# A change to a kernel

A Trainium2 kernel in raw Bass. Each change is traced through the code before it is run; then its result is given, and at the end why.

## The inputs

From the reference program:

~~~python
D_MODEL = 1024
BATCH = 1
SEQ = 512
DEPTH = 2
GRID_W = 64
CTX_LEN = 256
HEAD_DIM = 64
ROPE_THETA = 10000.0
Q_BLOCK = 128
MLA_HEADS = 8
MLA_Q_RANK = 256
MLA_KV_RANK = 128
MLA_NOPE = 64
MLA_ROPE = 32
MLA_V = 64
SWA_HEADS = 8
SWA_KV_HEADS = 2
SWA_GROUP = SWA_HEADS // SWA_KV_HEADS
WINDOW = 128
DIFF_HEADS = D_MODEL // (2 * HEAD_DIM)
D_FF = 2816
ALPHA = (2 * DEPTH) ** 0.25
BETA = (8 * DEPTH) ** -0.25
LN_EPS = 1e-5
RMS_EPS = 1e-6
NEG_INF = -1e30
N_EVEN = (DEPTH + 1) // 2
N_ODD = DEPTH // 2
EVEN_Q_SIZES = (MLA_Q_RANK, SWA_HEADS * HEAD_DIM)
EVEN_KV_SIZES = (MLA_KV_RANK, MLA_ROPE, SWA_KV_HEADS * HEAD_DIM, SWA_KV_HEADS * HEAD_DIM)
EVEN_Q_COLS = sum(EVEN_Q_SIZES)
EVEN_IN = EVEN_Q_COLS + sum(EVEN_KV_SIZES)
EVEN_OUT = MLA_HEADS * MLA_V + SWA_HEADS * HEAD_DIM
DIFF_QK_COLS = DIFF_HEADS * 2 * HEAD_DIM
ODD_IN = 3 * DIFF_QK_COLS
ODD_OUT = DIFF_HEADS * 2 * HEAD_DIM
DEPTH_2 = 1
SSM_WIDTH = D_MODEL // 2
SSM_GROUP = 16
SSM_STATE = 64
DT_MIN = 1e-3
def setup_inputs(seed=0):
    out = dict(first_inputs(seed))
    for name, value in second_inputs(seed + 1).items():
        if name != "x":
            out[name + "_2"] = value
    return out
def setup_inputs(seed=0):
    import zlib
    import numpy as np
    out = dict(_drawn_inputs(seed))
    spreads = {}
    factors = {'b_mod': 7.227,
     'ln1_g': 2.992,
     'ln1_b': 2.835,
     'ln2_g': 3.077,
     'ffn_conv_b': 8.0,
     'mla_q_norm': 8.0,
     'mla_w_qb': 5.814,
     'mla_kv_norm': 8.0,
     'swa_sink': 31.842,
     'diff_lam_q1': 8.0,
     'diff_lam_k1': 5.751,
     'diff_lam_q2': 38.0,
     'diff_lam_k2': 64.0,
     'diff_subln_g': 64.0,
     'mix_norm_g_2': 2.919,
     'ssm_lam_re_2': 200.0,
     'q_norm_g_2': 29.467,
     'k_norm_g_2': 30.691,
     'cmp_pe_2': 12.269,
     'ffn_norm_g_2': 13.573,
     'ln2_b': 4.091,
     'ssm_lam_im_2': 42.776,
     'ssm_b_re_2': 57.928,
     'ssm_b_im_2': 57.464,
     'ssm_c_re_2': 57.408,
     'ssm_c_im_2': 57.296,
     'ssm_log_dt_2': 44.368}
    for name, (base, spread) in spreads.items():
        noise = np.random.default_rng([zlib.crc32(name.encode()), seed]).standard_normal(out[name].shape)
        drawn = base * np.exp(spread * noise) if base else spread * noise
        out[name] = jnp.asarray(drawn.astype(out[name].dtype))
    for name, factor in factors.items():
        out[name] = (out[name] * factor).astype(out[name].dtype)
    return out
~~~

## The kernel

This version passes the check below. Parts that the changes do not touch are left out, as marked.

~~~python
import math
from contextlib import ExitStack
import numpy as np
import concourse.bass as bass
from concourse import mybir
F32 = mybir.dt.float32
F32R = mybir.dt.float32r
I32 = mybir.dt.int32
ALU = mybir.AluOpType
ACT = mybir.ActivationFunctionType
AX_X = mybir.AxisListType.X
P = 128
D = 1024
KD = D // P
S, L = 512, 256
T = S + L
# ... lines 17 to 19 left out
HD = 64
MLA_H, NOPE, ROPE = 8, 64, 32
MLA_D = NOPE + ROPE
SWA_H, KV_H = 8, 2
DIFF_H = 8
# ... lines 25 to 35 left out
W_RING = 4
# ... lines 37 to 39 left out
PS_RING = 4
# ... lines 41 to 67 left out
       + [("vg", c) for c in range(3)])
# ... lines 69 to 80 stand in the diff
    rest = IN2[4:-3]
# ... lines 82 to 106 left out
CONSTS = [("ident", 128), ("rot64", 128), ("rot32", 32), ("cos64", S), ("sin64", S),
# ... lines 108 to 110 left out
    at, out = 0, {}
# ... lines 112 to 116 left out
C_AT, C_N = columns(CONSTS)
def build(nc, io, known):
# ... lines 119 to 122 left out
    with ExitStack() as ctx:
        def sb(name, shape, dt=F32):
            return ctx.enter_context(nc.sbuf_tensor(name, shape, dt))
        X = sb("X", [P, KD, T])
# ... lines 127 to 130 left out
        Y = sb("Y", [P, Y_N])
        HS = nc.alloc_sbuf_tensor_at("HS", [P, H_N], F32R, offset=h_at)
# ... lines 133 to 135 left out
        C = sb("C", [P, C_N])
# ... lines 137 to 139 left out
        stat = sb("stat", [P, 128])
        MSUM = sb("MSUM", [P, 2, P])
# ... lines 142 to 148 stand in the diff
        def par(name, lo=0, n=None, rows=slice(0, P)):
            a, m = P_AT[name]
            return PR[rows, a + lo:a + lo + (m - lo if n is None else n)]
        def sem(name):
            return ctx.enter_context(nc.semaphore(name))
# ... lines 154 to 187 left out
        low_rank_squared = sem("low_rank_squared")
# ... lines 189 to 194 stand in the diff
        pool_step = sem("pool_step")
# ... lines 196 to 199 left out
        row_max = sem("row_max")
        rows_normalised = sem("rows_normalised")
# ... lines 202 to 206 left out
        ssm_out = sem("ssm_out")
# ... lines 208 to 215 stand in the diff
        def one(name, key=None):
            given[name] = given.get(name, 0) + 1
            known[name, key] = given[name]
# ... lines 219 to 230 stand in the diff
            return 16 * (w_index[key] // W_RING + 1)
        def w_last_job(key, *chunk):
            known["chunk", w_index[chunk]] = ("job", key)
# ... lines 234 to 237 left out
        def released(eng, c):
            how = known.get(("chunk", c), ("used", 0))
            if wplan[c][0] == "mod" and by_gpsimd(*wplan[c][1:]):
                eng.wait_ge(mod_summed, value("mod_summed", wplan[c]))
            elif how[0] == "job":
                eng.wait_ge(psum_filled[slot(how[1])], turn(how[1]))
            else:
                eng.wait_ge(weights_used, value("weights_used", how[1]))
# ... lines 246 to 255 left out
        def part(buf, at, *dims):
            n = int(np.prod(dims))
            v = buf[:, at:at + n]
            if len(dims) == 1:
                return v
            names = "abc"[:len(dims)]
            return v.rearrange(f"p ({' '.join(names)}) -> p {' '.join(names)}",
                               **dict(zip(names, dims)))
        HT2 = part(HS, 0, 2, KD, T)
        HS2 = part(HS, 0, 2, KD, S)
        QS = part(Y, 0, 4, T)
        KS = part(Y, 4 * T, KV_H, T)
# ... lines 268 to 275 stand in the diff
        ROT = part(Y, 24 * T, T)
        ROPE32 = part(Y, 25 * T, 2, S)
        QM = part(Y, 0, MLA_H, T)
# ... lines 279 to 285 stand in the diff
        HTMP = part(Y, 24 * T, 3, T)
# ... lines 287 to 289 left out
        P1 = part(Y, 16384, 4, T)
        PT1 = part(Y, 16384 + 4 * T, T)
        PT1B = part(H32, 0, T)
        OD = part(H32, 8192, DIFF_H, S)
# ... lines 294 to 315 left out
        HID = part(Y, 15872, 2, P)
# ... lines 317 to 327 left out
        ONS = part(YS, 16384, 2, 4, S)
# ... lines 329 to 333 left out
        def h_parts(n):
            return HT2 if n == T else HS2
# ... lines 336 to 353 stand in the diff
                     + [("kva",), ("kr",), ("ks", 0), ("ks", 1), ("vs",)])
        def head_done_at(i, lag):
            return (i - lag) // 4 if i >= lag and (i - lag) % 4 == 0 and (i - lag) // 4 < DIFF_H - 1 else None
        def key_tiles(u):
            kind, h, i = u
            if kind == "nsa":
                return [(j, "after" if j == i else None) for j in range(i + 1)]
            if i >= 4:
                return [(4, None), (5, None)]
            if kind in ("mla", "diff"):
# ... lines 364 to 369 stand in the diff
                if runs and runs[-1][1] + runs[-1][2] == j and c % 4:
                    runs[-1][2] += 1
                else:
                    runs.append([c, j, 1])
            return runs
        @block.sync
        def _(sp):
# ... lines 377 to 381 left out
            for c, key in enumerate(wplan):
                if c == W_RING:
                    sp.dma_start(C[:], io["consts"]).then_inc(consts_landed, 16)
                if c >= W_RING:
                    before = wplan[c - W_RING]
                    if before in s_index:
                        sp.wait_ge(weights_split, s_index[before] + 1)
# ... lines 389 to 393 left out
            for lo, hi in ((0, 4), (4, 7), (7, KD)):
                sp.wait_ge(psum_drained[slot(("down", 2, 1, hi - 1))], turn(("down", 2, 1, hi - 1)))
                sp.dma_start(io["out"][:, lo:hi, :], X[:, lo:hi, 0:S]).then_inc(out_stored, 16)
            sp.wait_ge(out_stored, 48)
        @block.tensor
        def _(pe):
            def mm(out, lhsT, rhs, first, last):
                return pe.matmul(out, lhsT, rhs, start=first, stop=last)
# ... lines 402 to 433 left out
            def token_major(key, chunk, src, tiles, n):
# ... lines 435 to 440 left out
                for t in tiles:
                    for k in range(KD):
                        x = [src[:, a, k, t * P:(t + 1) * P] for a in range(2)]
                        ins = products(ps[:, t * n:(t + 1) * n], x, (w[:, 0, k], w[:, 1, k]),
# ... lines 445 to 451 stand in the diff
                by_vector = early and m in EARLY_VECTOR
# ... lines 453 to 458 left out
                elif direct:
                    pe.wait_ge(weights_landed[w_slot(*chunk)], w_turn(*chunk))
# ... lines 461 to 467 stand in the diff
                    for s in range(2):
                        ins = mm(PS[slot(chunk)][:, s:s + 1], DSUM[:, EARLY_VECTOR.index(m), s, :],
# ... lines 470 to 519 left out
            def rotate(key, src, name="rot64", rows=slice(0, P)):
                take((key, "rot"))
                if turn((key, "rot")) > 1:
# ... lines 523 to 531 stand in the diff
                        ps = PS[slot((u, "scores", t))]
                        for c, j, n in score_runs(u):
                            q, k = score(u, t, j, n)
                            ins = mm(ps[:, c * P:(c + n) * P], q, k, True, True)
                        ins.then_inc(psum_filled[slot((u, "scores", t))], 1)
                def transposes(u, i):
                    pe.wait_ge(rows_normalised, value("rows_normalised", u))
                    take((u, "turned"))
                    if turn((u, "turned")) > 1:
                        pe.wait_ge(psum_drained[slot((u, "turned"))], turn((u, "turned")) - 1)
                    ps = PS[slot((u, "turned"))]
                    pbuf = rows_of(u, i)
                    for c in range(len(key_tiles(u))):
                        ins = pe.transpose(ps[:, c * P:(c + 1) * P], pbuf[:, c * P:(c + 1) * P],
                                           const("ident"))
                    ins.then_inc(psum_filled[slot((u, "turned"))], 1)
                def output(u, i):
                    pe.wait_ge(psum_drained[slot((u, "turned"))], turn((u, "turned")))
                    take((u, "out"))
                    if turn((u, "out")) > 1:
                        pe.wait_ge(psum_drained[slot((u, "out"))], turn((u, "out")) - 1)
# ... lines 553 to 571 stand in the diff
                n = T if rngs is ALL else S
# ... lines 573 to 636 left out
                pe.wait_ge(rope_done, value("rope_done", ("qs", m)))
# ... lines 638 to 654 stand in the diff
            for h in range(MLA_H):
                project(("qm", h), lambda k: wq[k][:, h * MLA_D:(h + 1) * MLA_D], 2,
                        lambda k, lo, n: QA[:, k, lo:lo + n], ALL, slice(0, MLA_D))
# ... lines 658 to 662 left out
            for h in range(MLA_H):
# ... lines 664 to 666 left out
                rotate(("qm", h), QM[64:96, h, 0:S], "rot32", slice(64, 96))
            for t in range(6):
                project(("vm", t), lambda k: KVA[:, t * P:(t + 1) * P], 1,
# ... lines 670 to 676 stand in the diff
            for h in range(MLA_H):
                pe.wait_ge(psum_drained[slot(("km", h))], turn(("km", h)))
            for t in range(6):
# ... lines 680 to 690 stand in the diff
            feed_forward(0, ALL)
            layer_norm("ln2_0", ("down", 0, 1), ALL)
            jobs = [("dq", m) for m in range(DIFF_H)] + [("dk", m) for m in range(DIFF_H)]
# ... lines 694 to 703 left out
            for g in range(2):
                for j in range(3):
                    take(("dv", g, j))
                    if turn(("dv", g, j)) > 1:
                        pe.wait_ge(psum_drained[slot(("dv", g, j))], turn(("dv", g, j)) - 1)
# ... lines 709 to 729 left out
            def diff_score(u, t, j, n):
                _, h, i = u
# ... lines 732 to 957 left out
        def _(act):
            def link(ins):
                n = steps["act_step"] = steps["act_step"] + 1
                ins.then_inc(act_step, 1)
                act.wait_ge(act_step, n)
# ... lines 963 to 971 left out
            def more_weights(chunk):
                for n in parts_due(steps["rounded"], chunk):
                    c = w_index[splits[n]]
                    act.wait_ge(weights_landed[c % W_RING], 16 * (c // W_RING + 1))
                    if n >= R_RING:
                        released(act, w_index[splits[n - R_RING]])
                    f = chunk_floats(splits[n])
                    act.activation(WS[:, n % R_RING, 0, 0:f], W[:, c % W_RING, 0:f], ACT.Copy)\
                        .then_inc(weights_rounded, 1)
                    steps["rounded"] = n + 1
            def round_input(key, k, src, dst):
                act.wait_ge(input_made, value("input_made", (key, k)))
                act.activation(dst, src, ACT.Copy).then_inc(input_rounded, one("input_rounded", (key, k)))
# ... lines 985 to 990 left out
            def layer_norm(key, n, then=None):
# ... lines 992 to 999 left out
                layer = int(key[-1])
                for k in range(KD):
                    act.wait_ge(normed, value("normed", (key, k)))
                    act.activation(X[:, k, 0:n], X[:, k, 0:n], ACT.Identity,
                                          bias=par(g, 8 * layer + k, 1)).then_inc(biased, one("biased", (key, k)))
# ... lines 1005 to 1012 left out
            def rms(key):
                root((key, "var"), R[:, 0:S], S, 1)
# ... lines 1015 to 1041 stand in the diff
                            act.wait_ge(psum_filled[slot((units[j - 2], "out"))], turn((units[j - 2], "out")))
                        copy_out((u, "turned"), turned_of(u, j)[:, 0:n], n=n)
            def feed_forward(f, n):
                for half, ms in halves():
# ... lines 1046 to 1049 left out
                    for m in ms:
# ... lines 1051 to 1055 left out
                        if f < 2:
                            act.activation(gc, ps[:, 0:n], ACT.Identity,
                                           scale=par("conv_w", f * 66 + 22 + m, 1),
                                           bias=par("conv_b", f * 22 + m, 1)).then_inc(gate_begun, one("gate_begun", (f, m)))
# ... lines 1060 to 1084 left out
            act.activation(silu_c[:].rearrange("p a b -> p (a b)"), par("c"), ACT.Silu).then_inc(condition_ready, one("condition_ready"))
# ... lines 1086 to 1091 left out
            for n, key in enumerate(EVEN_JOBS):
# ... lines 1093 to 1111 left out
                if 2 <= n < 10:
                    more_weights(("mod", 0, EARLY + n - 2))
                if n == 7:
# ... lines 1115 to 1121 stand in the diff
                copy_out(("km", h), KM[0:HD, h, :], slice(0, HD))
# ... lines 1123 to 1129 stand in the diff
            feed_forward(0, T)
            layer_norm("ln2_0", T, "diff")
# ... lines 1132 to 1137 left out
            for g in range(2):
                for c in range(3):
                    more_weights(("diff_in", 16 + 4 * g + c))
                for j in range(3):
                    key = ("dv", g, j)
                    act.wait_ge(psum_filled[slot(key)], turn(key))
                    act.activation(VD[:, 2 * j:2 * j + 2, g * S:(g + 1) * S],
                                   PS[slot(key)][:].rearrange("p (t c) -> p t c", t=2),
                                   ACT.Copy).then_inc(psum_drained[slot(key)], 1)
                more_weights(("diff_in", 19 + 4 * g))
            act.wait_ge(lambda_logs, value("lambda_logs"))
            act.activation(stat[:, 34:36], stat[:, 32:34], ACT.Exp).then_inc(lambda_exps, one("lambda_exps"))
            def square_head(h):
                last = (("diff", h, 3), "out")
                act.wait_ge(psum_drained[slot(last)], turn(last))
                act.activation(SQD, OD[:, h, :], ACT.Square).then_inc(head_squared, one("head_squared", h))
# ... lines 1154 to 1305 left out
            def link(ins):
                n = steps["pool_step"] = steps["pool_step"] + 1
                ins.then_inc(pool_step, 1)
                pool.wait_ge(pool_step, n)
# ... lines 1310 to 1378 left out
        def _(dve):
            def link(ins):
                n = steps["dve_step"] = steps["dve_step"] + 1
                ins.then_inc(dve_step, 1)
                dve.wait_ge(dve_step, n)
            tt, ts, stt = dve.tensor_tensor, dve.tensor_scalar, dve.scalar_tensor_tensor
            def modulation(layer, n):
                dve.wait_ge(psum_filled[slot(("mod", layer, n))], turn(("mod", layer, n)))
                ns = mod_streams(layer, n)
                ts(MOD[:, layer, n, 0:ns], PS[slot(("mod", layer, n))][:, 0:ns], par("b_mod", 48 * layer + n, 1),
                   None, ALU.add).then_inc(psum_drained[slot(("mod", layer, n))], 1)
                if n in (15, 39):
                    dve.wait_ge(psum_drained[slot(("mod", layer, n))], turn(("mod", layer, n)))
                    sc = MOD[:, layer, n - 7:n + 1, 0:ns]
                    link(ts(sc, sc, 1.0, None, ALU.add))
            def more_weights(chunk):
                for n in parts_due(steps["split"], chunk):
                    dve.wait_ge(weights_rounded, n + 1)
                    c, f = w_index[splits[n]], chunk_floats(splits[n])
                    tt(WS[:, n % R_RING, 1, 0:f], W[:, c % W_RING, 0:f],
                       WS[:, n % R_RING, 0, 0:f].bitcast(F32), ALU.subtract).then_inc(weights_split, 1)
                    steps["split"] = n + 1
# ... lines 1401 to 1447 left out
            def layer_norm(key, n, after):
                layer, g = int(key[-1]), key[:3] + "_g"
                dve.wait_ge(psum_drained[slot(({"ln1": ("mix%d" % layer,), "ln2": ("down", layer, 1)}[key[:3]]) + (KD - 1,))], turn(({"ln1": ("mix%d" % layer,), "ln2": ("down", layer, 1)}[key[:3]]) + (KD - 1,)))
# ... lines 1451 to 1470 left out
            def rms(key, g):
# ... lines 1472 to 1474 left out
                for k in range(KD + 1):
                    if 3 <= k < KD:
                        dve.wait_ge(input_ready, value("input_ready", (f, k - 3)))
                    if k < KD:
                        stt(HTMP[:, k % 3, 0:S], X2(k), par(g, k, 1), R[:, 0:S], ALU.mult, ALU.mult)\
# ... lines 1480 to 1538 stand in the diff
                n = T if rngs is ALL else S
                gate = None if f == 2 else lambda m, s: MOD[:, f, 40 + m, s:s + 1]
                for half, ms in halves():
                    def activation_rest(m):
                        dve.wait_ge(input_rounded, value("input_rounded", ("ff", f, m)))
                        a = a_parts(n)
                        tt(a[:, 1, m - ms[0], :], GC[:, m % 3, 0:n], a[:, 0, m - ms[0], :].bitcast(F32),
                           ALU.subtract).then_inc(activated, one("activated", (f, m)))
# ... lines 1547 to 1716 left out
            for n in range(11):
# ... lines 1718 to 1729 left out
                if n == 8:
                    dve.wait_ge(psum_drained[slot(("qa_ms",))], turn(("qa_ms",)))
                    link(dve.reciprocal(RST[:, 0, :], RST[:, 0, :]))
                    for m in range(2):
                        ins = stt(QA[:, m, :], QA[:, m, :], par("q_norm", m, 1), RST[:, 0, :], ALU.mult, ALU.mult)
                    ins.then_inc(low_rank_normed, one("low_rank_normed", 0))
                if n == 9:
# ... lines 1737 to 1759 stand in the diff
            layer_norm("ln2_0", T, (1, 0, "diff"))
            jobs = [("dq", m) for m in range(DIFF_H)] + [("dk", m) for m in range(DIFF_H)]
# ... lines 1762 to 1769 left out
            dve.wait_ge(lambda_exps, value("lambda_exps"))
# ... lines 1771 to 1777 stand in the diff
# ... lines 1778 to 1791 left out
            def in2(key):
# ... lines 1793 to 1798 left out
                elif what in ("kc", "vc"):
# ... lines 1800 to 1802 left out
                    for half in range(2):
                        rows = slice(64 * half, 64 * half + 64)
# ... lines 1805 to 1989 left out
    def cols(w, at, n=P):
# ... lines 1991 to 2053 left out
    for n, key in enumerate(plan):
# ... lines 2055 to 2060 left out
    def rows(v, n=1):
# ... lines 2062 to 2137 left out
    known = {}
    for _ in range(2):
# ... lines 2140 to 2147 left out
~~~

## The check

Each version is built for the chip and then run in the instruction-level simulator with its race detector on. The run must end, and the outputs must be finite and agree with the reference within bounds. A version can fail by a data race, a semaphore race, a deadlock, NaN or inf, wrong values, a read of memory that it has not written, or a refusal by the build. The simulator fills memory that was never written with NaN and refuses most reads of bytes that still belong to an earlier tile.

## Change 1, to the kernel above

~~~diff
--- before.py
+++ after.py
@@ -69,12 +69,17 @@
 EARLY = 2 * KD
 EARLY_VECTOR = (1, 3, 6, 9, 11, 14)
 SUMMED = EARLY + 9
+SUMMED_AT = (2, 5, 8, 11, 14, 16, 19, 22)
 def by_gpsimd(layer, n):
+    if layer == 0 and SUMMED <= n < 40:
+        return n % 2 == 1
     return n >= (SUMMED if layer == 0 else 16) or (n % 2 == 1 and (layer == 1 or n > EARLY))
 def mod0_at_unit(i):
-    return [SUMMED + i // 3] if i % 3 == 0 and SUMMED + i // 3 < 40 else []
+    if i in SUMMED_AT:
+        return [SUMMED + 2 * SUMMED_AT.index(i)] + [SUMMED + 2 * SUMMED_AT.index(i) + 1] * (i < SUMMED_AT[-1])
+    return []
 def mod0_at_mla_unit(i):
-    return [40 + i // 6] if i % 6 == 0 else []
+    return [40 + i // 3] if i % 3 == 2 else []
 def mod_streams(layer, n):
     return 1 if layer == 1 and n >= 16 else 2
 def keys_at_state_tile(i):
@@ -142,7 +147,10 @@
         MPROD = sb("MPROD", [P, 4, P])
         DECAY = sb("DECAY", [P, SSM_T])
         eps = sb("eps", [P, 3])
-        PS = [ctx.enter_context(nc.psum_tensor(f"PS{i}", [P, 1024], F32)) for i in range(PS_RING)]
+        PSA = ctx.enter_context(nc.psum_tensor("PSA", [P, PS_RING, 1024], F32))
+        PSF = PSA[:].rearrange("p a b -> p (a b)")
+        PS = [PSA[:, i, :] for i in range(PS_RING)] + [PSF[:, 3584:4096]]
+        PAIR_T = PSF[:, 2048:3584]
         def const(name, rows=slice(0, P)):
             a, n = C_AT[name]
             return C[rows, a:a + n]
@@ -189,6 +197,7 @@
         mixed = sem("mixed")
         normed = sem("normed")
         out_stored = sem("out_stored")
+        outputs_done = sem("outputs_done")
         params_landed = sem("params_landed")
         phasor_parts = sem("phasor_parts")
         phasors = sem("phasors")
@@ -208,8 +217,8 @@
         states_ready = sem("states_ready")
         x_landed = sem("x_landed")
         weights_used = sem("weights_used")
-        psum_filled = [sem(f"psum_filled{i}") for i in range(PS_RING)]
-        psum_drained = [sem(f"psum_drained{i}") for i in range(PS_RING)]
+        psum_filled = [sem(f"psum_filled{i}") for i in range(len(PS))]
+        psum_drained = [sem(f"psum_drained{i}") for i in range(len(PS))]
         weights_landed = [sem(f"weights_landed{i}") for i in range(W_RING)]
         steps = {"act_step": 0, "dve_step": 0, "pool_step": 0, "rounded": 0, "split": 0}
         given = {}
@@ -219,12 +228,16 @@
             return 1
         def value(name, key=None):
             return known.get((name, key), 1)
-        def take(key):
-            known["job", key] = given["jobs"] = given.get("jobs", -1) + 1
+        def take(key, at=None):
+            if at is None:
+                given["jobs"] = given.get("jobs", -1) + 1
+                at = given["jobs"] % PS_RING
+            given["slot", at] = given.get(("slot", at), 0) + 1
+            known["job", key] = (at, given["slot", at])
         def slot(key):
-            return known.get(("job", key), 0) % PS_RING
+            return known.get(("job", key), (0, 1))[0]
         def turn(key):
-            return known.get(("job", key), 0) // PS_RING + 1
+            return known.get(("job", key), (0, 1))[1]
         def w_slot(*key):
             return w_index[key] % W_RING
         def w_turn(*key):
@@ -268,8 +281,8 @@
         VS = part(Y, 6 * T, 6, P)
         SQ = part(Y, 7 * T, 3, T)
         RST = part(Y, 10 * T, 2, T)
-        PSWA = part(Y, 12 * T, 3, T)
-        PTSWA = part(Y, 15 * T, 2, T)
+        PSWA = part(Y, 12 * T, 4, T)
+        PTSWA = part(Y, 16 * T, 2, 2 * T)
         QA = part(Y, 20 * T, 2, T)
         KVA = part(Y, 22 * T, T)
         KR = part(Y, 23 * T, T)
@@ -279,7 +292,7 @@
         KM = part(Y, 8 * T, MLA_H, T)
         VM = part(Y, 16 * T, 6, 512)
         PMLA = part(Y, 20 * T, 3, T)
-        PTMLA = part(Y, 23 * T, 2, T)
+        PTMLA = part(Y, 23 * T, 2, 2 * T)
         LSQ = part(Y, 0, KD, T)
         R = part(Y, 8 * T, T)
         DSUM = part(Y, 18688, len(EARLY_VECTOR), 2, P)
@@ -336,18 +349,19 @@
         def a_parts(n):
             return part(YS, 0, 2, HALF, n)
         def rows_of(u, i):
-            return {"swa": PSWA, "mla": PMLA}[u[0]][:, i % 3, :] if u[0] != "diff" else P1[:, 2 * (i % 2), :]
-        def extra(units):
-            return 0 if units[0][0] == "diff" else 1
+            return P1[:, 2 * (i % 2), :]
         def turned_of(u, i):
-            if u[0] == "diff":
-                return (PT1, PT1B)[i % 2]
-            return {"swa": PTSWA, "mla": PTMLA}[u[0]][:, i % 2, :]
+            return (PT1, PT1B)[i % 2]
+        def pair_rows(u, n, t):
+            j = 2 * n + t
+            return PSWA[:, j % 4, :] if u[0] == "swa" else PMLA[:, j % 3, :]
+        def pair_turned(u, n):
+            return {"swa": PTSWA, "mla": PTMLA}[u[0]][:, n % 2, :]
         def X2(k):
             return X[:, k, 0:S]
         block = ctx.enter_context(nc.Block())
-        SWA_UNITS = [("swa", h, i) for h in range(SWA_H) for i in range(6)]
-        MLA_UNITS = [("mla", h, i) for h in range(MLA_H) for i in range(6)]
+        SWA_UNITS = [("swa", p, i) for p in range(SWA_H // 2) for i in range(6)]
+        MLA_UNITS = [("mla", p, i) for p in range(MLA_H // 2) for i in range(6)]
         DIFF_UNITS = [("diff", h, i) for h in range(DIFF_H) for i in range(4)]
         NSA_UNITS = [("nsa", h, i) for h in range(NSA_H) for i in range(4)]
         EVEN_JOBS = ([("qa", 0), ("qa", 1)] + [("qs", m) for m in range(4)]
@@ -364,6 +378,16 @@
                 return [(j, None) for j in range(6)]
             near = {i - 1: "before", i: None, i + 1: "after"}
             return [(4, None), (5, None)] + [(j, near[j]) for j in near if 0 <= j < 4]
+        def out_job(u):
+            return (u[0], u[1], u[2] // 2), "out"
+        def turned_read(eng, u):
+            if u[2] % 2:
+                eng.wait_ge(psum_filled[slot(out_job(u))], turn(out_job(u)))
+            else:
+                eng.wait_ge(outputs_done, value("outputs_done", u))
+        def masked_tiles(u):
+            masks = [(c, m) for c, (j, m) in enumerate(key_tiles(u)) if m]
+            return [c for c, _ in masks], [m for _, m in masks]
         def score_runs(u):
             runs = []
             for c, (j, _) in enumerate(key_tiles(u)):
@@ -445,7 +469,7 @@
                                        k == 0, k == KD - 1)
                 ins.then_inc(psum_filled[slot(key)], 1)
                 w_last_job(key, *chunk)
-            def modulation(layer, m):
+            def modulation(layer, m, at=None):
                 chunk = ("mod", layer, m)
                 early = layer == 0 and m < EARLY
                 direct = not by_gpsimd(layer, m)
@@ -461,7 +485,7 @@
                     w = W[:, w_slot(*chunk), :].rearrange("p (k c) -> p k c", c=P)
                 else:
                     pe.wait_ge(mod_summed, value("mod_summed", chunk))
-                take(chunk)
+                take(chunk, at)
                 if turn(chunk) > 1:
                     pe.wait_ge(psum_drained[slot(chunk)], turn(chunk) - 1)
                 if by_vector:
@@ -523,9 +547,60 @@
                     pe.wait_ge(psum_drained[slot((key, "rot"))], turn((key, "rot")) - 1)
                 ps = PS[slot((key, "rot"))]
                 mm(ps[rows, 0:S], const(name, rows), src, True, True).then_inc(psum_filled[slot((key, "rot"))], 1)
+            def pair_attention(units, score, values, also):
+                def scores(u, n):
+                    for t in range(2):
+                        key = (u, "scores", t)
+                        take(key, t)
+                        if turn(key) > 1:
+                            pe.wait_ge(psum_drained[slot(key)], turn(key) - 1)
+                        for c, j, nj in score_runs(u):
+                            q, k = score(u, t, j, nj)
+                            ins = mm(PS[slot(key)][:, c * P:(c + nj) * P], q, k, True, True)
+                        ins.then_inc(psum_filled[slot(key)], 1)
+                def transposes(u, n):
+                    key = (u, "turned")
+                    take(key, 2)
+                    if turn(key) > 1:
+                        pe.wait_ge(psum_drained[slot(key)], turn(key) - 1)
+                    nk = len(key_tiles(u))
+                    for t in range(2):
+                        pe.wait_ge(rows_normalised, value("rows_normalised", (u, t)))
+                        rows = pair_rows(u, n, t)
+                        for c in range(nk):
+                            ins = pe.transpose(PAIR_T[:, (nk * t + c) * P:(nk * t + c + 1) * P],
+                                               rows[:, c * P:(c + 1) * P], const("ident"))
+                    ins.then_inc(psum_filled[slot(key)], 1)
+                def output(u, n):
+                    key = out_job(u)
+                    if u[2] % 2 == 0:
+                        take(key, 4)
+                        if turn(key) > 1:
+                            pe.wait_ge(psum_drained[slot(key)], turn(key) - 1)
+                    pe.wait_ge(psum_drained[slot((u, "turned"))], turn((u, "turned")))
+                    at = P * (u[2] % 2)
+                    tiles = key_tiles(u)
+                    for c, (j, _) in enumerate(tiles):
+                        for t in range(2):
+                            k = (len(tiles) * t + c) * P
+                            ins = mm(PS[slot(key)][HD * t:HD * t + HD, at:at + P], values(u, t, j),
+                                     pair_turned(u, n)[:, k:k + P], c == 0, c == len(tiles) - 1)
+                    if u[2] % 2:
+                        ins.then_inc(psum_filled[slot(key)], 1)
+                    else:
+                        ins.then_inc(outputs_done, one("outputs_done", u))
+                for n in range(len(units) + 2):
+                    if n < len(units):
+                        scores(units[n], n)
+                    if 1 <= n <= len(units):
+                        transposes(units[n - 1], n - 1)
+                    if n >= 2:
+                        output(units[n - 2], n - 2)
+                    if n < len(units) and n % 2:
+                        also(n)
             def attention(units, score, values, dv, also=None):
                 def scores(u):
-                    for t in range(2 if u[0] == "diff" else 1):
+                    for t in range(2):
                         take((u, "scores", t))
                         if turn((u, "scores", t)) > 1:
                             pe.wait_ge(psum_drained[slot((u, "scores", t))], turn((u, "scores", t)) - 1)
@@ -553,19 +628,17 @@
                     ps = PS[slot((u, "out"))]
                     pt = turned_of(u, i)
                     tiles = key_tiles(u)
-                    base = 0 if dv == P else HD * (u[1] % 2)
                     for c, (j, _) in enumerate(tiles):
-                        ins = mm(ps[base:base + dv, 0:P], values(u, j), pt[:, c * P:(c + 1) * P],
+                        ins = mm(ps[0:dv, 0:P], values(u, j), pt[:, c * P:(c + 1) * P],
                                  c == 0, c == len(tiles) - 1)
                     ins.then_inc(psum_filled[slot((u, "out"))], 1)
-                e = extra(units)
-                for i in range(len(units) + 2 + e):
+                for i in range(len(units) + 2):
                     if i < len(units):
                         scores(units[i])
-                    if i >= 2 + e:
-                        output(units[i - 2 - e], i - 2 - e)
-                    if 1 + e <= i <= len(units) + e:
-                        transposes(units[i - 1 - e], i - 1 - e)
+                    if i >= 2:
+                        output(units[i - 2], i - 2)
+                    if 1 <= i <= len(units):
+                        transposes(units[i - 1], i - 1)
                     if also and i < len(units):
                         also(i)
             def feed_forward(f, rngs):
@@ -638,17 +711,20 @@
             for g in range(KV_H):
                 pe.wait_ge(rope_done, value("rope_done", ("ks", g)))
             def swa_score(u, t, j, n):
-                _, h, i = u
-                r = slice(HD * (h % 2), HD * (h % 2) + HD)
-                return QS[r, h // 2, i * P:(i + 1) * P], KS[r, h // 4, j * P:(j + n) * P]
+                _, p, i = u
+                r = slice(HD * t, HD * t + HD)
+                return QS[r, p, i * P:(i + 1) * P], KS[r, p // 2, j * P:(j + n) * P]
             def later_modulation(i):
                 for n in mod0_at_unit(i):
-                    modulation(0, n)
-            attention(SWA_UNITS, swa_score, lambda u, j: VS[:, j, (u[1] // 4) * HD:(u[1] // 4 + 1) * HD], HD,
-                      later_modulation)
+                    modulation(0, n, 4)
+            pair_attention(SWA_UNITS, swa_score,
+                           lambda u, t, j: VS[:, j, (u[1] // 2) * HD:(u[1] // 2 + 1) * HD], later_modulation)
             pe.wait_ge(low_rank_normed, value("low_rank_normed", 0))
-            for u in SWA_UNITS[-4:]:
-                pe.wait_ge(psum_drained[slot((u, "out"))], turn((u, "out")))
+            def pairs_done(units, mod):
+                for u in units[-4::2]:
+                    pe.wait_ge(psum_drained[slot(out_job(u))], turn(out_job(u)))
+                pe.wait_ge(psum_drained[slot(mod)], turn(mod))
+            pairs_done(SWA_UNITS, ("mod", 0, 39))
             for k in range(2):
                 pe.wait_ge(weights_landed[w_slot("w_qb", k)], w_turn("w_qb", k))
             wq = [W[:, w_slot("w_qb", k), 0:768] for k in range(2)]
@@ -670,7 +746,8 @@
                         lambda k, lo, n: w[:, 512 + lo:512 + lo + n], LAT)
             w_last_job(("vm", 5), "w_kvb")
             def mla_score(u, t, j, n):
-                _, h, i = u
+                _, p, i = u
+                h = 2 * p + t
                 return QM[0:MLA_D, h, i * P:(i + 1) * P], KM[0:MLA_D, h, j * P:(j + n) * P]
             pe.wait_ge(rope_done, value("rope_done", ("qm", MLA_H - 1)))
             pe.wait_ge(shared_key_spread, value("shared_key_spread"))
@@ -680,11 +757,10 @@
                 pe.wait_ge(psum_drained[slot(("vm", t))], turn(("vm", t)))
             def last_modulation(i):
                 for n in mod0_at_mla_unit(i):
-                    modulation(0, n)
-            attention(MLA_UNITS, mla_score, lambda u, j: VM[:, j, u[1] * HD:(u[1] + 1) * HD], HD,
-                      last_modulation)
-            for u in MLA_UNITS[-4:]:
-                pe.wait_ge(psum_drained[slot((u, "out"))], turn((u, "out")))
+                    modulation(0, n, 4)
+            pair_attention(MLA_UNITS, mla_score,
+                           lambda u, t, j: VM[:, j, (2 * u[1] + t) * HD:(2 * u[1] + t + 1) * HD], last_modulation)
+            pairs_done(MLA_UNITS, ("mod", 0, 47))
             for m in range(KD):
                 tile(("mix0", m), ("mix0", m), HT2, ALL)
             layer_norm("ln1_0", ("mix0",), ALL)
@@ -1015,27 +1091,48 @@
                 then = {"mix_norm": "mix", "ffn_norm": 2}[key]
                 for k in range(KD):
                     round_input(then, k, HTMP[:, k % 3, 0:S], HS2[:, 0, k, :])
+            def pair_attention(units, also=None):
+                for n in range(len(units) + 1):
+                    if n < len(units):
+                        u = units[n]
+                        w = len(key_tiles(u)) * P + (u[0] == "swa")
+                        at = 8 * (n % 2)
+                        for t in range(2):
+                            key = (u, "scores", t)
+                            act.wait_ge(row_max, value("row_max", (u, t)))
+                            if u[0] == "mla" and 2 * n + t >= 3:
+                                m = n - 2 + t
+                                act.wait_ge(psum_filled[slot((units[m], "turned"))], turn((units[m], "turned")))
+                            act.activation(pair_rows(u, n, t)[:, 0:w], PS[slot(key)][:, 0:w], ACT.Exp,
+                                           bias=stat[:, at + t:at + t + 1],
+                                           accum_out=stat[:, at + 2 + t:at + 3 + t]).then_inc(psum_drained[slot(key)], 1)
+                    if n >= 1:
+                        u = units[n - 1]
+                        w = len(key_tiles(u)) * P
+                        if n >= 3:
+                            turned_read(act, units[n - 3])
+                        act.wait_ge(psum_filled[slot((u, "turned"))], turn((u, "turned")))
+                        act.activation(pair_turned(u, n - 1)[:, 0:2 * w], PAIR_T[:, 0:2 * w], ACT.Copy)\
+                            .then_inc(psum_drained[slot((u, "turned"))], 1)
+                    if also:
+                        also(n)
             def attention(units, also=None):
-                e = extra(units)
-                for i in range(len(units) + 1 + e):
+                for i in range(len(units) + 1):
                     if also:
                         also(i)
                     if i < len(units):
                         u = units[i]
                         n = len(key_tiles(u)) * P
-                        for t in range(2 if u[0] == "diff" else 1):
+                        for t in range(2):
                             act.wait_ge(psum_filled[slot((u, "scores", t))], turn((u, "scores", t)))
                             ps = PS[slot((u, "scores", t))]
                             act.wait_ge(row_max, value("row_max", (u, t)))
                             at = 8 * (i % 2) + t
-                            if u[0] == "swa":
-                                act.activation(stat[:, at + 4:at + 5], par("sink", u[1], 1), ACT.Exp,
-                                               bias=stat[:, at:at + 1])
-                            dst = P1[:, 2 * (i % 2) + t, 0:n] if u[0] == "diff" else rows_of(u, i)[:, 0:n]
-                            act.activation(dst, ps[:, 0:n], ACT.Exp, bias=stat[:, at:at + 1],
-                                                      accum_out=stat[:, at + 2:at + 3]).then_inc(psum_drained[slot((u, "scores", t))], 1)
-                    if i >= 1 + e:
-                        j = i - 1 - e
+                            act.activation(P1[:, 2 * (i % 2) + t, 0:n], ps[:, 0:n], ACT.Exp, bias=stat[:, at:at + 1],
+                                           accum_out=stat[:, at + 2:at + 3])\
+                                .then_inc(psum_drained[slot((u, "scores", t))], 1)
+                    if i >= 1:
+                        j = i - 1
                         u = units[j]
                         n = len(key_tiles(u)) * P
                         if j >= 2:
@@ -1115,7 +1212,7 @@
                     root(("qa_ms",), RST[:, 0, :], T, 1, 4.0)
                 if n == 8:
                     root(("kva_ms",), RST[:, 1, :], T, 1, 8.0)
-            attention(SWA_UNITS)
+            pair_attention(SWA_UNITS)
             for h in range(MLA_H):
                 copy_out(("qm", h), QM[0:MLA_D, h, :], slice(0, MLA_D), scale=MLA_D ** -0.5)
             for h in range(MLA_H):
@@ -1123,7 +1220,7 @@
             for m in range(6):
                 copy_out(("vm", m), VM[:, m, :], n=512)
             more_weights(("w_kvb",))
-            attention(MLA_UNITS, lambda i: more_weights(("mod", 0, 47)) if i == 46 else None)
+            pair_attention(MLA_UNITS, lambda i: more_weights(("mod", 0, 47)) if i == 23 else None)
             for m in range(KD):
                 more_weights(("mix0", m))
             layer_norm("ln1_0", T, 0)
@@ -1480,59 +1577,77 @@
                             .then_inc(input_made, one("input_made", (f, k)))
                     if k:
                         input_rest(f, k - 1, S)
-            def attention(units, dst, also=None):
-                e = extra(units)
-                for i in range(len(units) + 2 + e):
+            def pair_attention(units, first_tile, also):
+                def keep_output(u):
+                    key = out_job(u)
+                    dve.wait_ge(psum_filled[slot(key)], turn(key))
+                    hi, lo = (HT2[:, a, first_tile + u[1], (u[2] - 1) * P:(u[2] + 1) * P] for a in range(2))
+                    link(dve.tensor_copy(hi, PS[slot(key)][:, 0:2 * P]))
+                    tt(lo, PS[slot(key)][:, 0:2 * P], hi.bitcast(F32), ALU.subtract)\
+                        .then_inc(psum_drained[slot(key)], 1)
+                for n in range(len(units) + 3):
+                    if n < len(units):
+                        u = units[n]
+                        w = len(key_tiles(u)) * P
+                        at = 8 * (n % 2)
+                        for t in range(2):
+                            key = (u, "scores", t)
+                            dve.wait_ge(psum_filled[slot(key)], turn(key))
+                            ps, k = PS[slot(key)], w
+                            if u[0] == "swa":
+                                ins = dve.tensor_copy(ps[:, w:w + 1], par("sink", 2 * u[1] + t, 1))
+                                at_c, masks = masked_tiles(u)
+                                if len(masks) == 2:
+                                    near = ps[:, 2 * P:6 * P].rearrange("p (b x c) -> p b x c", b=2, x=2)[:, :, 0, :]
+                                    a, _ = C_AT["before"]
+                                    ins = tt(near, near, C[:, a:a + 2 * P].rearrange("p (b c) -> p b c", b=2), ALU.add)
+                                elif masks:
+                                    near = ps[:, at_c[0] * P:at_c[0] * P + P]
+                                    ins = tt(near, near, const(masks[0]), ALU.add)
+                                link(ins)
+                                k += 1
+                            dve.tensor_reduce(stat[:, at + t:at + t + 1], ps[:, 0:k], AX_X, ALU.max, negate=True)\
+                                .then_inc(row_max, one("row_max", (u, t)))
+                    if n >= 3 and units[n - 3][2] % 2:
+                        keep_output(units[n - 3])
+                    if n < len(units):
+                        w = len(key_tiles(u)) * P
+                        for t in range(2):
+                            dve.wait_ge(psum_drained[slot((u, "scores", t))], turn((u, "scores", t)))
+                            inv = stat[:, at + 4 + t:at + 5 + t]
+                            link(dve.reciprocal(inv, stat[:, at + 2 + t:at + 3 + t]))
+                            rows = pair_rows(u, n, t)[:, 0:w]
+                            ts(rows, rows, inv, None, ALU.mult)\
+                                .then_inc(rows_normalised, one("rows_normalised", (u, t)))
+                        also(n)
+            def attention(units, also=None):
+                for i in range(len(units) + 2):
                     if i < len(units):
                         u = units[i]
                         tiles = key_tiles(u)
-                        for t in range(2 if u[0] == "diff" else 1):
+                        for t in range(2):
                             dve.wait_ge(psum_filled[slot((u, "scores", t))], turn((u, "scores", t)))
-                            ps = PS[slot((u, "scores", t))]
                             nm = stat[:, 8 * (i % 2) + t:8 * (i % 2) + t + 1]
-                            for c, (j, mask) in enumerate(tiles):
-                                if mask:
-                                    part_ = ps[:, c * P:(c + 1) * P]
-                                    link(tt(part_, part_, const(mask), ALU.add))
-                            ins = dve.tensor_reduce(nm, ps[:, 0:len(tiles) * P], AX_X, ALU.max, negate=True)
-                            if u[0] == "swa":
-                                link(ins)
-                                ins = ts(nm, nm, stat[:, 40 + u[1]:41 + u[1]], None, ALU.min)
-                            ins.then_inc(row_max, one("row_max", (u, t)))
-                    if i >= 2 + e:
-                        u = units[i - 2 - e]
+                            dve.tensor_reduce(nm, PS[slot((u, "scores", t))][:, 0:len(tiles) * P], AX_X, ALU.max,
+                                              negate=True).then_inc(row_max, one("row_max", (u, t)))
+                    if i >= 2:
+                        u = units[i - 2]
                         dve.wait_ge(psum_filled[slot((u, "out"))], turn((u, "out")))
-                        ps = PS[slot((u, "out"))]
-                        rows = slice(0, P) if u[0] == "diff" else slice(HD * (u[1] % 2), HD * (u[1] % 2) + HD)
-                        if u[0] == "diff":
-                            dve.tensor_copy(OD[:, u[1], u[2] * P:(u[2] + 1) * P], ps[rows, 0:P])\
-                                .then_inc(psum_drained[slot((u, "out"))], 1)
-                        else:
-                            hi, lo = dst(u)
-                            link(dve.tensor_copy(hi, ps[rows, 0:P]))
-                            tt(lo, ps[rows, 0:P], hi.bitcast(F32), ALU.subtract)\
-                                .then_inc(psum_drained[slot((u, "out"))], 1)
-                    if e <= i < len(units) + e:
-                        j = i - e
-                        u = units[j]
+                        dve.tensor_copy(OD[:, u[1], u[2] * P:(u[2] + 1) * P], PS[slot((u, "out"))][:, 0:P])\
+                            .then_inc(psum_drained[slot((u, "out"))], 1)
+                    if i < len(units):
+                        u = units[i]
                         n = len(key_tiles(u)) * P
-                        at = 8 * (j % 2)
-                        nt = 2 if u[0] == "diff" else 1
-                        for t in range(nt):
+                        at = 8 * (i % 2)
+                        for t in range(2):
                             dve.wait_ge(psum_drained[slot((u, "scores", t))], turn((u, "scores", t)))
-                        sums, inv = stat[:, at + 2:at + 2 + nt], stat[:, at + 5:at + 5 + nt]
-                        if u[0] == "swa":
-                            link(tt(sums, sums, stat[:, at + 4:at + 5], ALU.add))
+                        sums, inv = stat[:, at + 2:at + 4], stat[:, at + 5:at + 7]
                         link(dve.reciprocal(inv, sums))
-                        if u[0] == "diff":
-                            link(ts(inv[:, 1:2], inv[:, 1:2], stat[:, 36:37], None, ALU.mult))
-                            p0, p1 = P1[:, 2 * (j % 2), 0:n], P1[:, 2 * (j % 2) + 1, 0:n]
-                            link(ts(p0, p0, inv[:, 0:1], None, ALU.mult))
-                            ins = stt(p0, p1, inv[:, 1:2], p0, ALU.mult, ALU.add)
-                        else:
-                            p = rows_of(u, j)[:, 0:n]
-                            ins = ts(p, p, inv, None, ALU.mult)
-                        ins.then_inc(rows_normalised, one("rows_normalised", u))
+                        link(ts(inv[:, 1:2], inv[:, 1:2], stat[:, 36:37], None, ALU.mult))
+                        p0, p1 = P1[:, 2 * (i % 2), 0:n], P1[:, 2 * (i % 2) + 1, 0:n]
+                        link(ts(p0, p0, inv[:, 0:1], None, ALU.mult))
+                        stt(p0, p1, inv[:, 1:2], p0, ALU.mult, ALU.add)\
+                            .then_inc(rows_normalised, one("rows_normalised", u))
                     if also and i < len(units):
                         also(i)
             def feed_forward(f, rngs):
@@ -1737,23 +1852,19 @@
                     dve.wait_ge(psum_drained[slot(("kva_ms",))], turn(("kva_ms",)))
                     link(dve.reciprocal(RST[:, 1, :], RST[:, 1, :]))
                     stt(KVA, KVA, par("kv_norm"), RST[:, 1, :], ALU.mult, ALU.mult).then_inc(low_rank_normed, one("low_rank_normed", 1))
-            def even_out(u):
-                kind, h, i = u
-                rows = slice(HD * (h % 2), HD * (h % 2) + HD)
-                return [HT2[rows, a, h // 2 + (4 if kind == "swa" else 0), i * P:(i + 1) * P] for a in range(2)]
             def later_modulation(i):
                 for n in mod0_at_unit(i):
                     modulation(0, n)
-            attention(SWA_UNITS, even_out, later_modulation)
+            pair_attention(SWA_UNITS, 4, later_modulation)
             for h in range(MLA_H):
                 rope(("qm", h), QM[mid, h, 0:S], mid, "32")
             more_weights(("w_kvb",))
             def last_modulation(i):
                 for n in mod0_at_mla_unit(i):
                     modulation(0, n)
-                if i == 47:
+                if i == 23:
                     more_weights(("mod", 0, 47))
-            attention(MLA_UNITS, even_out, last_modulation)
+            pair_attention(MLA_UNITS, 0, last_modulation)
             residual(("mix0",), "mix0", ALL, lambda m, s: MOD[:, 0, 16 + m, s:s + 1], lambda m: [("mix0", m)])
             layer_norm("ln1_0", T, (0, 1, 0))
             feed_forward(0, ALL)
@@ -1771,7 +1882,7 @@
             link(tt(stat[:, 36:37], stat[:, 35:36], stat[:, 34:35], ALU.subtract))
             link(ts(stat[:, 36:37], stat[:, 36:37], -LAMBDA_INIT, None, ALU.add))
             link(ts(stat[:, 37:38], par("subln"), 1.0 - LAMBDA_INIT, None, ALU.mult))
-            attention(DIFF_UNITS, None)
+            attention(DIFF_UNITS)
             dve.wait_ge(head_rooted, value("head_rooted"))
             dve.reciprocal(stat[:, 64:96], stat[:, 64:96]).then_inc(head_inverted, one("head_inverted"))
             for h in range(DIFF_H + 1):
~~~

### Trace

**Step 1. Hunks in order.**
- `by_gpsimd`: layer 0, chunks 25..39, odd numbers only are summed by GPSIMD. `SUMMED_AT` places chunks 25..39 at units 2, 5, 8, 11, 14, 16, 19, 22. `mod0_at_mla_unit` places 40..47 at units 2, 5, ..., 23.
- PSUM becomes one tensor `PSA`, four slots of 1024 floats. `PS[4]` is floats 3584:4096 (bank 7), and `PAIR_T` is 2048:3584 (banks 4 to 6).
- New semaphore `outputs_done`. `psum_filled` and `psum_drained` get a fifth member.
- `take` records (slot, turn). `slot` and `turn` default to (0, 1) for a key never taken.
- `PSWA` 4 rows, `PTSWA` and `PTMLA` 2 x 2T, in Y.
- Units pair two heads, so SWA and MLA have 24 units each.
- `out_job`, `turned_read`, `masked_tiles`; PE `modulation` gains `at`.
- PE, ACT and DVE get `pair_attention`; the old `attention` serves diff only. The callers follow.

**Step 2. PSUM shapes.** `PSA` is 4 x 1024 x 4 = 16384 bytes per partition, all of PSUM. Slot 0 is banks 0-1 and slot 1 is banks 2-3. The widest MLA unit has 6 key tiles, so the turned pair takes 12 x 128 = 1536 floats, exactly `PAIR_T`. The widest SWA unit has 5 tiles: 1280 floats. Each 128-wide transpose starts on a multiple of 128 and stays in one bank. These fit.

**Step 3. Entry into banks 4 to 7.** Slots 2 and 4 overlap ring slot 3, and the turn wait for slot 2 does not look at slot 3. Could a slot 3 job still be undrained? The first transpose waits `rows_normalised` from DVE, which itself waited for `psum_drained` of the scores by ACT. Both stand after those engines' earlier drains in program order, and the skill's PSUM page calls the ScalarE and VectorE queues strict FIFO. Some of the EVEN_JOBS lines are left out; the printed order gives no fault.

**Step 4. Sink and masks.** For u=("swa",0,1) the tiles are 4, 5, 0, 1, 2 and w = 640. DVE writes the sink to column 640, adds the masks at columns 256:384 and 512:640, and reduces 0:641. For i=0 the mask is at c=3, for i=3 at c=2, and for i=4 there is none. All of it is fp32, with one PSUM input per VectorE instruction. ACT reads w+1 columns, so the sink enters the sum. `rows` are 769 at most below T=768: 641. Good.

**Step 5. Correction and Y layout.** The bound in step 4 is simply 641 ≤ 768. `PSWA` ends at 16T, `PTSWA` at 20T, `PTMLA` at 27T, the same end as `HTMP`. `PMLA` has 3 rows, and ACT waits for the transposes of the third-last row. For n=2, t=0: j=4, m=0, row 4 % 3 = 1 was row 1 of unit 0. That is covered.

**Step 6. The output accumulation.** Even and odd units write columns 0:128 and 128:256 of bank 7. The start flag of the odd unit clears bits, not data, as the skill's PSUM page states, and the even unit's group is finished by then. The two heads lie in different quadrants. The values survive.

**Step 7. The modulation calls, PE against DVE.** PE has:
`if n < len(units) and n % 2:` / `also(n)`.
DVE has `also(n)` under `if n < len(units):` alone. Are the same chunks handled on both?
- n=2: `mod0_at_unit(2)` = [25, 26]. PE skips it, since 2 % 2 = 0. DVE runs both.
- n=5: [27, 28] on both.
- n=8, 14, 16, 22: DVE only. n=11 and 19: both.
- MLA: 40, 42, 44, 46 (units 2, 8, 14, 20) on DVE only.

The printed early phase stops short of 25: `more_weights(("mod", 0, EARLY + n - 2))` covers 16..23 and `SUMMED` is 25. So PE never takes ("mod", 0, 25), and `known.get(("job", key), (0, 1))` gives slot 0, turn 1.

**Step 8. What DVE does at n=2.** It waits `psum_filled[0] >= 1`, met long before, then executes `ts(MOD[:, 0, 25, 0:2], PS[0][:, 0:2], ...)` and increments `psum_drained[0]`; the same again for 26. PS[0] is the scores slot of t=0.

What orders this read against PE's scores(3)? PE waits `psum_drained[0]` at the turn of unit 2's scores, which ACT's exp meets. DVE's read comes later, after both `rows_normalised` of unit 2. Before scores(3) PE waited on `rows_normalised` of unit 1, on the turned drain of unit 0 and on slot 4; none follows DVE's chunk 25. So PE writes PS[0][:, 0:128] for unit 3, and DVE reads PS[0][:, 0:2], with nothing between them. The bank is the same and the partitions are the same: an unordered pair and a PSUM bank hazard.

**Step 9. The count on `psum_drained[0]`.** Let it be v after unit 2's exp. DVE adds 2, giving v+2. PE's scores(4) waits for v+1, meant for ACT's exp on unit 3, and finds it already met. PE can then overwrite scores that ACT still reads. This is also a semaphore that the wrong increments can satisfy, but it comes after step 8.

**Step 10. Chunks 27, 28 at n=5.** Slot 4 by then: out of units 0-1 has turn 1, out of units 2-3 turn 2, taken at n=4 and filled by `output(units[3])` at n=5. `modulation(0, 27, 4)` takes turn 3 and waits `psum_drained[4] >= 2`. That drain is `keep_output(units[3])`, at DVE n=6, after DVE waits for unit 6's scores, which PE issues after `also(5)`. DVE itself also stops at n=5, waiting for `psum_filled[4] >= 3`. A cycle, certain if the run gets so far.

**Step 11. Weighing.** Two faults stand: the unordered read of PS[0] at DVE n=2 against PE's scores(3), and the slot 4 cycle at n=5. Wrong MOD values would follow from the first. The first lies on every schedule, because no semaphore joins the pair, and it is met three units before the cycle. The forecast is a data race on PS[0], with the deadlock as the next candidate if the detector does not stop the run there.

Verdict before the run: it fails with a data race (chance of passing: 3 in 100).

### Result

The version failed with a data race.

~~~text
PsumBankConflict: PSUM bank conflict (core 0): DVE READ(PSA) and the earlier PE WRITE(PSA) both use PSUM bank 0, partitions 0-31, and nothing orders them: the earlier instruction is PE instruction #821 and engine DVE is only synchronized with PE instructions through #801.
Prior Instruction I-1909 :  PE Matmult out=[dt.float32@PSA_set+256:[[4096, 128], [1, 256]]] in=[dt.float32@Y_set+3328:[[20736, 64], [1, 256]], dt.float32@Y_set+384:[[20736, 64], [1, 128]]] start_tensor_calc=True stop_tensor_calc=True tile_size=(64, 128) tile_position=(0, 0)  update:S[psum_filled0]++1
Current Instruction I-20907 : DVE TensorScalarPtr wait:S[psum_filled0]>=1 out=[dt.float32@MOD_set+50:[[192, 128], [1, 2]]] in=[dt.float32@PSA_set:[[4096, 128], [1, 2]], dt.float32@PR_set+41:[[736, 128], [1, 1]]] op0=AluOpType.add reverse0=False op1=AluOpType.bypass reverse1=False apply_transpose=False is_tensor_scalar_addr=False is_scalar_tensor_tensor=False is_tensor_tensor_scan=False negate_second_output=False  update:S[psum_drained0]++1
~~~

## Trying a fix

Steps 7, 8 and 10 found both halves. The message's read of `PSA` bank 0 into `MOD` column 50 is chunk 25, waiting only `psum_filled0` >= 1; PE #821 is scores(3), #801 DVE's known point. Both engines must run each chunk while slot 4 is free: even units, before `output`.

~~~diff
--- before.py
+++ after.py
@@ -70,5 +70,5 @@
 EARLY_VECTOR = (1, 3, 6, 9, 11, 14)
 SUMMED = EARLY + 9
-SUMMED_AT = (2, 5, 8, 11, 14, 16, 19, 22)
+SUMMED_AT = (2, 4, 8, 10, 14, 16, 20, 22)
 def by_gpsimd(layer, n):
     if layer == 0 and SUMMED <= n < 40:
@@ -80,5 +80,5 @@
     return []
 def mod0_at_mla_unit(i):
-    return [40 + i // 3] if i % 3 == 2 else []
+    return [40 + SUMMED_AT.index(i)] if i in SUMMED_AT else []
 def mod_streams(layer, n):
     return 1 if layer == 1 and n >= 16 else 2
@@ -595,8 +595,8 @@
                     if 1 <= n <= len(units):
                         transposes(units[n - 1], n - 1)
+                    if n < len(units):
+                        also(n)
                     if n >= 2:
                         output(units[n - 2], n - 2)
-                    if n < len(units) and n % 2:
-                        also(n)
             def attention(units, score, values, dv, also=None):
                 def scores(u):
~~~

At even n slot 4 holds a finished pair, which DVE drains in `keep_output` before `also(n)`. PE has already issued scores(n) and transposes(n - 1), so the drain and ACT's exp need nothing later from PE; the next output waits for the last modulation drain. All 15 and 8 chunks are placed by unit 22. The left-out weight plan and GPSIMD order could still disagree with the paired units, and no run has reached the later phases, so the odds are moderate. Chance of passing: 66 in 100.

The patched version passed the check.

The run bears out steps 7 and 8. Step 10's cycle was never run, and no run tested the three hunks apart; the patched version was not run on a chip. The fault is cured: PE now takes every chunk DVE reads.

"At even n slot 4 holds a finished pair" fails at n=2: in the SWA loop nothing has taken slot 4 before, and in the MLA loop its last job was drained before the loop. Given up: at a unit that carries a chunk, PE's output of the unit two back now waits behind DVE's normalising of unit n; DVE could call `also(n)` right after `keep_output`.

## Why change 1 failed

The rule is in the message and in the skill's PSUM page: two engines on one bank and quadrant must be ordered. Before the change, PE and DVE both ran the callback under `if also and i < len(units):`, so each chunk had its own slot and turn. On a chip an overlap of the two would raise `PSUM_COLLISION`, as that page states; whatever the timing, scores would enter `MOD` as modulation.

The trace in hindsight. The forecast was right, and by the right cause: step 7 found the unequal conditions, step 8 the pair.

Too narrow in step 8: "PE writes PS[0][:, 0:128] for unit 3". Its runs are 0:256 (tiles 4, 5) and 256:512 (tiles 2, 3); the message names the second, still bank 0. False in step 8: before scores(3) PE had not waited on slot 4. The output of units 0-1 is the first job there, with turn 1, and `if turn(key) > 1:` skips the wait; the conclusion stands without it. Step 4's "rows are 769 at most" should be 641, as step 5 put right.

Step 10's cycle recounts correctly: turn 3 needs `psum_drained[4]` >= 2, which DVE gives at n=6. The patched version has neither that cycle nor step 9's extra counts. Step 3 rested on left-out lines; the patched version adds no wait on slot 3 and passed, so the check met no fault at that entry. The message settles the default slot of step 7.

To carry over. When a change gives two engines each their own loop over a shared schedule, list the indices at which each one runs the callback; a key that PE never takes but another engine looks up falls back silently to the default slot and turn.
